# A change to a kernel

A Trainium2 kernel in raw Bass. Each change is traced through the code before it is run; then its result is given, and at the end why.

## The inputs

From the reference program:

~~~python
D_MODEL = 1024
BATCH = 1
SEQ = 1024
DEPTH = 1
SB_HEADS = 8
SB_HEAD_DIM = D_MODEL // SB_HEADS
SB_WIDTH = SB_HEADS * SB_HEAD_DIM
SB_BLOCK = 128
HG_HEADS = 8
HG_KEY_DIM = 128
HG_VAL_DIM = D_MODEL // HG_HEADS
HG_KEY_WIDTH = HG_HEADS * HG_KEY_DIM
HG_VAL_WIDTH = HG_HEADS * HG_VAL_DIM
HG_CHUNK = 64
N_BRANCHES = 2
RMS_EPS = 1e-6
IN_WIDTHS = (SB_WIDTH, SB_WIDTH, SB_WIDTH, SB_WIDTH,
             HG_KEY_WIDTH, HG_KEY_WIDTH, HG_VAL_WIDTH, HG_VAL_WIDTH,
             N_BRANCHES * D_MODEL)
IN_WIDTH = sum(IN_WIDTHS)
kernel_name = "hybrid_stickbreak_hgrn2_gated"
_drawn_inputs = setup_inputs
def setup_inputs(seed: int = 0) -> dict:
    key = jax.random.key(seed)
    ks = jax.random.split(key, 11)
    f32 = jnp.float32
    x = jax.random.normal(ks[0], (BATCH, SEQ, D_MODEL), f32)
    norm_g = 1.0 + 0.02 * jax.random.normal(ks[1], (DEPTH, D_MODEL), f32)
    w_in = jax.random.normal(ks[2], (DEPTH, D_MODEL, IN_WIDTH), f32) * D_MODEL ** -0.5
    b_gate = 0.1 * jax.random.normal(ks[3], (DEPTH, N_BRANCHES * D_MODEL), f32)
    lb_logits = 0.5 * jax.random.normal(ks[4], (DEPTH + 1, HG_HEADS, HG_KEY_DIM), f32)
    hg_norm_g = 1.0 + 0.02 * jax.random.normal(ks[5], (DEPTH, HG_HEADS, HG_VAL_DIM), f32)
    w_sb_proj = jax.random.normal(ks[6], (DEPTH, SB_WIDTH, D_MODEL), f32) * SB_WIDTH ** -0.5
    w_hg_proj = jax.random.normal(ks[7], (DEPTH, HG_VAL_WIDTH, D_MODEL), f32) * HG_VAL_WIDTH ** -0.5
    w_out = jax.random.normal(ks[8], (DEPTH, D_MODEL, D_MODEL), f32) * D_MODEL ** -0.5
    final_norm_g = 1.0 + 0.02 * jax.random.normal(ks[9], (D_MODEL,), f32)
    return {"x": x, "norm_g": norm_g, "w_in": w_in, "b_gate": b_gate, "lb_logits": lb_logits,
            "hg_norm_g": hg_norm_g, "w_sb_proj": w_sb_proj, "w_hg_proj": w_hg_proj,
            "w_out": w_out, "final_norm_g": final_norm_g}
def setup_inputs(seed=0):
    import zlib
    import numpy as np
    out = dict(_drawn_inputs(seed))
    spreads = {}
    factors = {'norm_g': 4.786,
     'b_gate': 4.224,
     'lb_logits': 3.246,
     'hg_norm_g': 8.0,
     'final_norm_g': 2.849}
    for name, (base, spread) in spreads.items():
        noise = np.random.default_rng([zlib.crc32(name.encode()), seed]).standard_normal(out[name].shape)
        drawn = base * np.exp(spread * noise) if base else spread * noise
        out[name] = __import__('jax').numpy.asarray(drawn.astype(out[name].dtype))
    for name, factor in factors.items():
        out[name] = (out[name] * factor).astype(out[name].dtype)
    return out
~~~

## The kernel

This version passes the check below. Parts that the changes do not touch are left out, as marked.

~~~python
from contextlib import ExitStack
import concourse.bass as bass
from concourse import mybir
F32 = mybir.dt.float32
F32R = mybir.dt.float32r
I32 = mybir.dt.int32
ACT = mybir.ActivationFunctionType
ALU = mybir.AluOpType
P = 128
D = 1024
S = 1024
KT = D // P
NT = S // P
HEADS = 8
HALF = S // 2
QUAD = KT // 2
EPS = 1e-6
BELOW_ALL = -1e30
SB_SCALE = float(P) ** -0.5
LEVELS = 7
TAKEN = LEVELS + 4
TAKEN_AT = {3: 7, 4: 9, 5: 11}
MASKED = 5
IDENT_MADE = 2
EARLIER_MADE = 8
CONSTANTS = EARLIER_MADE + 2 * MASKED
SB_Q, SB_K, SB_V, SB_Z, HG_Q, HG_F, HG_I, HG_Z, GATES = range(9)
P1, P6, P7, P5, P2, P3, P4 = range(7)
PRODUCTS = 7
FIRST_ORDER = (P1, P2, P4, P5, P7, P6, P3)
PAIR_BANKS = ((0, 1, 2, 3), (1, 0, 3, 2))
FIRST_BANKS = {P1: 0, P2: 1, P4: 4, P5: 3, P7: 2, P6: 5, P3: 6}
SPLIT_ORDER = (P1, P7, P6, P5, P2, P3, P4)
FIRST_SPLIT_ORDER = (P1, P2, P4, P5, P7, P6, P3)
SPLITS_BEFORE = {s: max(SPLIT_ORDER.index(t) for t in range(s + 1)) + 1 for s in range(PRODUCTS)}
RAW_T7, RAW_T5, RAW_T6, RAW_T4 = range(1, 5)
HEAD_PAIRS = ((SB_Q, SB_K), (SB_V, SB_Z), (HG_Q, HG_F), (HG_I, HG_Z))
QK_PAIR, VZ_PAIR, QF_PAIR, IZ_PAIR, GATE_PAIR = range(5)
N_HEAD_PAIRS = HEADS * len(HEAD_PAIRS)
N_GATE_PANELS = 2 * D // P
N_GATE_PAIRS = N_GATE_PANELS // 2
N_PAIRS = N_HEAD_PAIRS + N_GATE_PAIRS
# ... lines 43 to 52 stand in the diff
OSB_FETCHED = {(1, 3): (0,), (2, 3): (2, 3), (3, 1): (1,), (3, 5): (4,), (4, 3): (5,), (7, 3): (6, 7)}
OSB_TIMES_Z = {2: (0,), 3: (2, 3), 4: (1,), 5: (4,), 6: (5,), 7: (6, 7)}
OSB_GATED = {3: (0,), 4: (2, 3), 5: (1,), 6: (4,), 7: (5, 6, 7)}
OSB_ORDER = (0, 2, 3, 1, 4, 5, 6, 7)
HG_PANEL0 = KT
OUT_PANEL0 = 2 * KT
OUT_COLUMNS = (2, 3, 0, 1, 4, 5, 6, 7)
LAST_HG_PANEL = HG_PANEL0 + KT - 1 + 2
NORM_PIECES = [(i, slice(0, D)) for i in range(NT - 1)] + [(NT - 1, slice(0, HALF)), (NT - 1, slice(HALF, D))]
def out_panel(e):
    return OUT_PANEL0 + e - (1 if e < 2 else 0)
def turn_group(j, part):
    return j if j < 4 else 4 + 2 * (j - 4) + part
TURNS = 12
def score_banks(j):
    n_banks = 1 if j < 4 else 2
    return 4 + (j % 2 if j < 4 else 0), n_banks, (j + 1) * P // n_banks
def need(engine, semaphore, value):
    if isinstance(value, int) and value <= 0:
        return
    engine.wait_ge(semaphore, value)
def products_before(n, s):
    if isinstance(n, int) and n == 0:
        return FIRST_ORDER.index(s) + 1
    return PRODUCTS * n + s + 1
def build(nc, x, norm_g, w_in, b_gate, lb_logits, hg_norm_g, w_sb, w_hg, w_out, final_g, out):
    ctx = ExitStack()
    with ctx:
        def sem(name):
            return ctx.enter_context(nc.semaphore(name))
        KB = 1024
        BLOCK = 4 * KB
        BASE = (nc.sbuf_base + 31) // 32 * 32
        def place(name, offset, free, dt=F32):
            return nc.alloc_sbuf_tensor_at(name, [P] + list(free), dt, offset=BASE + offset)
        OPERAND = 16 * KB
        a_hi = [place(f"a_hi{s}", s * OPERAND, [QUAD, HALF], F32R) for s in range(PRODUCTS)]
        a_lo = [place(f"a_lo{s}", s * OPERAND + 8 * KB, [QUAD, HALF], F32R) for s in range(PRODUCTS)]
        raw_s1 = place("raw_s1", P5 * OPERAND + 8 * KB, [QUAD, HALF])
        raw_a11 = place("raw_a11", P7 * OPERAND + 8 * KB, [QUAD, HALF])
        raw_a22 = place("raw_a22", P6 * OPERAND + 8 * KB, [QUAD, HALF])
        raw_a12 = place("raw_a12", P3 * OPERAND + 8 * KB, [QUAD, HALF])
        raw_a21 = place("raw_a21", P3 * OPERAND, [QUAD, HALF])
        W = PRODUCTS * OPERAND
        w_raw = place("w_raw", W, [2, KT, P])
        w_other = place("w_other", W + 38 * KB + 3 * BLOCK, [2, KT, P])
        b_hi = place("b_hi", W + 8 * KB, [PRODUCTS, QUAD, P], F32R)
        b_lo = place("b_lo", W + 22 * KB, [PRODUCTS, QUAD, P], F32R)
        b_sum = place("b_sum", W + 22 * KB, [PRODUCTS, QUAD, P])
        t2 = place("t2", W + 36 * KB, [QUAD, P])
        w_hi = place("w_hi", W + 8 * KB, [4, KT, P], F32R)
        w_lo = place("w_lo", W + 24 * KB, [4, KT, P], F32R)
        REST = W + 38 * KB
        def block_at(i):
            return REST + i * BLOCK + (32 if i > 12 else 0) + (32 if i > 14 else 0)
        u2 = place("u2", block_at(0), [HALF])
        u3 = place("u3", block_at(0) + 2 * KB, [HALF])
        z_out = place("z_out", block_at(1), [S])
        v_tok = place("v_tok", block_at(2), [NT, P])
        k_hi = place("k_hi", block_at(3), [S], F32R)
        k_lo = place("k_lo", block_at(4), [S], F32R)
        k_raw = place("k_raw", block_at(4), [S])
        q_hi = place("q_hi", block_at(5), [S], F32R)
        q_lo = place("q_lo", block_at(6), [S], F32R)
        q_raw = place("q_raw", block_at(6), [S])
        o_sb = place("o_sb", block_at(6), [S])
        hq = place("hq", block_at(7), [S])
        hk = place("hk", block_at(8), [S])
        sq_lo = place("sq_lo", block_at(8), [S], F32R)
        forget = place("forget", block_at(9), [S])
        sq_hi = place("sq_hi", block_at(9), [S], F32R)
        i_tok = place("i_tok", block_at(10), [NT, P])
        beta = [place("beta0", block_at(11), [S]), place("beta1", block_at(13), [S])]
        kappa = [place("kappa0", block_at(12), [S + 1]), place("kappa1", block_at(14), [S + 1])]
        wT = place("wT", block_at(15), [NT, P])
        quad_hi = place("quad_hi", block_at(11), [S], F32R)
        qk_hi = place("qk_hi", block_at(12), [S], F32R)
        quad_raw = place("quad_raw", block_at(13), [S])
        quad_lo = place("quad_lo", block_at(13), [S], F32R)
        pair_hi = place("pair_hi", block_at(14), [HALF], F32R)
        pair_raw = place("pair_raw", block_at(14) + 2 * KB, [HALF])
        pair_lo = place("pair_lo", block_at(14) + 2 * KB, [HALF], F32R)
        turn_in = place("turn_in", block_at(15), [S])
# ... lines 136 to 214 left out
        product_done = sem("product_done")
# ... lines 216 to 236 left out
        pv_done = sem("pv_done")
# ... lines 238 to 315 left out
        def pair_bank(n, s):
            r1, r6, r7, r5 = PAIR_BANKS[n % 2]
            return banks[:, {P1: r1, P6: r6, P7: r7, P5: r5, P2: r1, P3: r5, P4: r7}[s], :]
# ... lines 319 to 325 left out
        def _(sp):
# ... lines 327 to 330 left out
            def load_pair(n, columns):
                if isinstance(n, int) and n == 1:
                    sp.wait_ge(w_ready, PRODUCTS)
# ... lines 334 to 435 left out
        def _(pool):
# ... lines 437 to 473 left out
            def split(n, order, s, raw):
                place_in = order.index(s) + 1
                pool.wait_ge(hi_ready, PRODUCTS * n + place_in)
# ... lines 477 to 487 left out
            def freed(n, s):
                pool.wait_ge(product_done, products_before(n - 1, s))
# ... lines 490 to 492 left out
            split(0, FIRST_SPLIT_ORDER, P2, raw_block(1, 0))
# ... lines 494 to 499 left out
            for i, (dst, s) in enumerate(((raw_a11, P1), (raw_a12, P2))):
# ... lines 501 to 505 left out
            def prepare(n, raw=w_raw, loaded=w_loaded, count=None):
# ... lines 507 to 518 left out
                freed(n, P2)
                split(n, SPLIT_ORDER, P2, raw_block(1, 0, raw))
# ... lines 521 to 533 left out
            for t in range(HG_PANEL0 + KT - 1):
                if t < 2:
                    pool.wait_ge(product_done, PRODUCTS * (N_PAIRS - 1) + (P7 if t == 0 else P2) + 1)
# ... lines 537 to 543 left out
        def _(act):
# ... lines 545 to 556 left out
            def raw_operand(s, raw=w_raw):
                return {P1: raw_block(0, 0, raw), P2: raw_block(1, 0, raw), P3: raw_block(1, 1, raw), P4: part_of(b_sum, P4),
# ... lines 559 to 565 left out
            def split(n, s, raw=w_raw, loaded=w_loaded, count=None):
# ... lines 567 to 570 left out
                act.wait_ge(product_done, products_before(n - 1, s))
# ... lines 572 to 577 left out
            split_first(P2)
            act.wait_ge(ng_in, 16)
            for k in range(KT):
                act.wait_ge(xT_done, k + 1)
                nc.scalar.activation(a_hi[P1 if k < QUAD else P2][:, k % QUAD, :], xT_bank(k), ACT.Copy,
# ... lines 583 to 599 left out
            def take_c11(n, dst):
                copy(halfs(dst, 0), pair_bank(n, P1)).then_inc(first_taken, 1)
            def copy_p1(pair, n):
                act.wait_ge(product_done, PRODUCTS * n + 1)
                act.wait_ge(block_taken, 5 * n - 2)
                copy(u3[:, :], pair_bank(pair, P1)).then_inc(p1_copied, 1)
            def pair_point(pair, n, p, next_raw=(), last=False):
# ... lines 607 to 609 left out
                following = {6: P1, 7: P7, 9: P6, 10: P5, 11: P2, 12: P3}
# ... lines 611 to 617 left out
                act.wait_ge(first_taken, 4 * h + 1)
                copy(q_hi[:, :], q_raw[:, :]).then_inc(q_hi_ready, 1)
            def take_tokens(dst, done):
                for g, bank in enumerate((attended, turned)):
                    act.wait_ge(tok_done, done + (g + 1))
                    copy(dst[:, 4 * g:4 * g + 4, :].rearrange("p t e -> p (t e)"), bank).then_inc(tok_ready, 1)
            def take_turned(h, j, part):
                g = turn_group(j, part)
                first = 4 * part
                n = min(4, j + 1 - first)
                act.wait_ge(wtr_done, 12 * h + g + 1)
                need(act, pv_done, 8 * h + j)
                copy(wT[:, first:first + n, :].rearrange("p t e -> p (t e)"), turned[:, 0:n * P]).then_inc(wT_ready, 1)
            def sigmoids(h, j):
                n = (j + 1) * P
                act.wait_ge(qk_done, 8 * h + j + 1)
                bank, n_banks, m = score_banks(j)
                score = banks[:, bank:bank + n_banks, 0:m]
                def keys(t):
                    return t[:, S - n:S].rearrange("p (c m) -> p c m", c=n_banks)
                nc.scalar.activation(keys(beta[j % 2]), score, ACT.Sigmoid, scale=SB_SCALE)
                nc.scalar.activation(keys(kappa[j % 2]), score, ACT.Sigmoid, scale=-SB_SCALE).then_inc(sig_done, 1)
            def finish_sb(h, b):
                act.wait_ge(pv_done, 8 * h + 4 * b + 4)
                copy(halfs(o_sb, b), attended).then_inc(sb_taken, 1)
            def attend_hg(a, u):
                if u in (6, 7):
                    size = 1 << (u - 1)
                    act.wait_ge(hs_done, TAKEN * a + u + 4)
                    chunks = scT[:, :].rearrange("p (n t) -> p n t", n=NT)
                    half = halfs(hb, (u + 1) % 2).rearrange("p (n t) -> p n t", n=NT)
                    for first in range(0, P, 2 * size):
                        last = copy(chunks[first:first + size, :, first + size:first + 2 * size],
                                    half[first:first + size, :, first // 2:first // 2 + size])
                    last.then_inc(hs_copied, 1)
                if u == 8:
                    act.wait_ge(ktr_done, a + 1)
                    act.wait_ge(decayed, 8 * a + 8)
                    for cols in (slice(0, HALF), slice(HALF, S - P)):
                        copy(forget[:, cols], hb[:, cols]).then_inc(kt_ready, 1)
                if u == 11:
                    act.wait_ge(ho_done, a + 1)
                    for b in range(2):
                        nc.scalar.activation(halfs(scT, b), halfs(hb, b), ACT.Square).then_inc(sq_done, 1)
                        nc.scalar.activation(halfs(sq_hi, b), halfs(hb, b), ACT.Square).then_inc(sq_hi_ready, 1)
                if u == 12:
                    act.wait_ge(hn_done, a + 1)
                    for b in range(2):
                        nc.scalar.activation(halfs(scT, b), (turned, attended)[b], ACT.Sqrt, bias=EPS).then_inc(rms_done, 1)
            def high_part(h, i):
                hi, raw, made = ((qk_hi, scT, 1), (pair_hi, pair_raw, 2), (quad_hi, quad_raw, 4))[i]
                act.wait_ge(product_made, 4 * h + made)
                if i == 2:
                    act.wait_ge(wtr_done, TURNS * h + turn_group(6, 1) + 1)
                nc.scalar.activation(hi[:, :], raw[:, :], ACT.Copy, scale=float(P)).then_inc(part_hi, 1)
            def first_half(h, attend):
                a = h - 1
                for u in range(POINTS):
                    pair, p = u // PAIR_POINTS, u % PAIR_POINTS
                    n = 4 * h + pair
                    if not (isinstance(h, int) and h == 0 and pair == 0 and p == 1):
                        pair_point(pair, n, p)
                    if u == 9 and (not isinstance(h, int) or h > 0):
                        act.wait_ge(product_done, PRODUCTS * n + P2 + 1)
                        need(act, sb_stored, 16 * h)
                        take_c11(pair, q_raw)
                    if u == PAIR_POINTS + 9:
                        act.wait_ge(product_done, PRODUCTS * n + P2 + 1)
                        need(act, tok_done, 4 * h)
                        take_c11(pair, turn_in)
                    if u == 12:
                        k_split(h)
                    if u == 14:
                        q_split(h)
                    if attend:
                        if u == I_AT:
                            take_tokens(i_tok, 4 * a + 2)
                        if u in HG_AT:
                            attend_hg(a, HG_AT[u])
            def second_half(h):
# ... lines 698 to 705 stand in the diff
                        need(act, hg_stored, 16 * h)
                        take_c11(pair, hq)
                    if u == PAIR_POINTS + 9:
                        act.wait_ge(product_done, PRODUCTS * n + P2 + 1)
                        act.wait_ge(pv_done, 8 * h + 8)
                        take_c11(pair, turn_in)
# ... lines 712 to 718 stand in the diff
                    if u == 13:
                        act.wait_ge(block_taken, 5 * (4 * h + 2) + 4)
                        nc.scalar.activation(forget[:, :], forget[:, :], ACT.Sigmoid).then_inc(hf_sig, 1)
                        act.wait_ge(hf_sig, h + 1)
                        nc.scalar.activation(forget[:, :], forget[:, :], ACT.Identity, scale=one_m_lb[:, bass.ds(h, 1)],
                                             bias=lb[:, bass.ds(h, 1)]).then_inc(forget_ready, 1)
                        act.wait_ge(forget_ready, h + 1)
                        nc.scalar.activation(hk[:, :], forget[:, :], ACT.Identity, scale=-1.0, bias=1.0).then_inc(hk_ready, 1)
                    if u == 15:
                        act.wait_ge(block_taken, 5 * (4 * h + 2) + 5)
                        act.wait_ge(first_taken, 4 * h + 3)
                        need(act, hg_norm, h)
                        nc.scalar.activation(scT[:, :], hq[:, :], ACT.Sigmoid).then_inc(hq_sig, 1)
                    if u in FINISH_AT:
                        finish_sb(h, FINISH_AT[u])
                    if u in HIGH_AT:
                        high_part(h, HIGH_AT[u])
            act.wait_ge(product_done, 1)
            copy(u3[:, :], banks[:, FIRST_BANKS[P1], :]).then_inc(p1_copied, 1)
            first_half(0, False)
            second_half(0)
            with act.Fori(0, HEADS - 1) as i:
                first_half(i + 1, True)
                second_half(i + 1)
            def make_gate(g, i, cols, src):
                return nc.scalar.activation(gate_out[i][:, cols], src, ACT.Sigmoid, bias=bg[:, 2 * g + i:2 * g + i + 1])
            def finish_gate(g):
                act.wait_ge(block_taken, 5 * (N_HEAD_PAIRS + g) + 5)
                make_gate(g, 0, slice(HALF, S), gate_out[0][:, HALF:S]).then_inc(gate_made[0], 1)
            def fetch_osb(e):
                act.dma_start(osb_raw[e][:, :], osb_d[e]).then_inc(osb_loads(e)[0], 16)
                act.dma_start(osb_z[e][:, :], z_d[e]).then_inc(osb_loads(e)[0], 16)
            def osb_sigmoid(e):
                act.wait_ge(osb_times_z, OSB_ORDER.index(e) + 1)
                nc.scalar.activation(osb_z[e][:, :], osb_z[e][:, :], ACT.Sigmoid).then_inc(osb_sig_done, 1)
            def osb_high(e):
                act.wait_ge(osb_gated, OSB_ORDER.index(e) + 1)
                copy(osb_hi[e][:, :], osb_raw[e][:, :]).then_inc(osb_hi_ready, 1)
            def fetch_ohg(e):
                act.dma_start(ohg_raw[e][:, :], ohg_d[e]).then_inc(ohg_loads(e)[0], 16)
                act.dma_start(z_in[e % 2][:, :], hz_d[e]).then_inc(ohg_loads(e)[0], 16)
            def gate_ohg(e):
                act.wait_ge(*ohg_loads(e))
                nc.scalar.activation(ohg_sig[e][:, :], z_in[e % 2][:, :], ACT.Sigmoid).then_inc(ohg_sig_done, 1)
            def split_panel(t, hi):
                act.wait_ge(panel_loaded[t % 2], 16 * (t // 2) + 16)
                copy(hi, w_raw[:, t % 2, :, :]).then_inc(panel_hi, 1)
            for g in range(N_GATE_PAIRS):
                n = N_HEAD_PAIRS + g
                done = PRODUCTS * n
                final = g == N_GATE_PAIRS - 1
                for p in range(PAIR_POINTS):
                    u = p + PAIR_POINTS * g
                    if p == 0 and g > 0:
                        finish_gate(g - 1)
                    pair_point(n, n, p, () if final else gate_raw(g + 1), final)
                    if u == I_AT:
                        take_tokens(i_tok, 4 * (HEADS - 1) + 2)
                    if g < 2 and u in HG_AT:
                        attend_hg(HEADS - 1, HG_AT[u])
                    if p == 9:
                        act.wait_ge(product_done, done + P2 + 1)
                        if g == 0:
                            act.wait_ge(z_stored, 16 * 2 * HEADS)
                        else:
                            act.wait_ge(gate_stored[0], 16 * g)
                        make_gate(g, 0, slice(0, HALF), pair_bank(n, P1)).then_inc(first_taken, 1)
                    if p == 12:
                        act.wait_ge(block_taken, 5 * n + 4)
                        make_gate(g, 1, slice(0, S), gate_out[1][:, :]).then_inc(gate_made[1], 1)
                    for e in OSB_FETCHED.get((g, p), ()):
                        if e == 0:
                            act.wait_ge(sb_stored, 16 * HEADS)
                            act.wait_ge(z_stored, 16 * 2 * HEADS)
                        if e == 1:
                            act.wait_ge(hg_stored, 16 * HEADS)
                        if e == 6:
                            act.wait_ge(product_done, done + P1 + 1)
                        fetch_osb(e)
                    if p == 9:
                        for e in OSB_TIMES_Z.get(g, ()):
                            osb_sigmoid(e)
                    if p == 7 and not final:
                        for e in OSB_GATED.get(g, ()):
                            osb_high(e)
                    if final and p in (7, 11, 12):
                        osb_high({7: 5, 11: 6, 12: 7}[p])
                    if final and p == 8:
                        split_panel(0, w_hi[:, 0, :, :])
            finish_gate(N_GATE_PAIRS - 1)
            for i in range(2):
                act.wait_ge(gate_stored[i], 16 * N_GATE_PAIRS)
            def fetch_gate(t):
                for b in range(2):
                    if t > 0:
                        act.wait_ge(gated, 2 * (t - 1) + b + 1)
                    else:
                        act.wait_ge(raw_sum, 4 * N_PAIRS)
                    act.dma_start(gate_in[:, b, :], halfs(gate_d[t], b)).then_inc(gate_loaded[b], 16)
            act.wait_ge(product_done, PRODUCTS * N_PAIRS)
# ... lines 819 to 859 left out
        def _(dve):
# ... lines 861 to 874 left out
            for k in range(KT):
                low_part(P1 if k < QUAD else P2, k, k, k + 1)
# ... lines 877 to 900 left out
            def take(n, taken, products, dst, bank, other):
                dve.wait_ge(product_done, PRODUCTS * n + products)
# ... lines 903 to 924 left out
            def take_c21(pair, n, h=None):
                dst = (q_raw, turn_in, hq, turn_in, gate_out[0])[pair]
# ... lines 927 to 932 left out
                if pair == IZ_PAIR:
                    dve.wait_ge(pv_done, 8 * h + 8)
# ... lines 935 to 1132 left out
            dve.wait_ge(product_done, 2)
            tt(halfs(q_raw, 0), first_bank(P2), u3[:, :], ALU.add).then_inc(first_taken, 1)
            dve.wait_ge(product_done, FIRST_ORDER.index(P6) + 1)
# ... lines 1136 to 1142 left out
            dve.wait_ge(product_done, PRODUCTS)
# ... lines 1144 to 1157 left out
            dve.wait_ge(pv_done, 8 * HEADS)
# ... lines 1159 to 1273 left out
        def _(pe):
# ... lines 1275 to 1287 left out
            def product_waits(n, s):
                if s == P1:
                    pe.wait_ge(w_ready, PRODUCTS * n + 1)
                if s == P6:
                    pe.wait_ge(w_ready, PRODUCTS * n + SPLITS_BEFORE[P6])
                    need(pe, first_taken, n)
                if s == P7:
                    pe.wait_ge(w_ready, PRODUCTS * n + SPLITS_BEFORE[P7])
                    need(pe, block_taken, 5 * (n - 1) + 4)
                if s == P5:
                    pe.wait_ge(w_ready, PRODUCTS * n + SPLITS_BEFORE[P5])
                    pe.wait_ge(block_taken, 5 * n)
                if s == P2:
                    pe.wait_ge(w_ready, PRODUCTS * n + SPLITS_BEFORE[P2])
                    pe.wait_ge(block_taken, 5 * n + 1)
                if s == P3:
                    pe.wait_ge(w_ready, PRODUCTS * n + SPLITS_BEFORE[P3])
                    pe.wait_ge(block_taken, 5 * n + 3)
                if s == P4:
                    pe.wait_ge(w_ready, PRODUCTS * n + SPLITS_BEFORE[P4])
            def project(parity, n, p):
# ... lines 1309 to 1312 left out
                if p % 2 == 1:
                    last.then_inc(product_done, 1)
            def tile(t, n):
                return t[:, n * P:(n + 1) * P]
            def turn_tokens():
                for bank, first in ((attended, 0), (turned, 4)):
                    for i in range(4):
                        last = nc.tensor.transpose(tile(bank, i), tile(turn_in, first + i), ident[:, :])
# ... lines 1321 to 1334 left out
            def turn(h, j, part):
                g = turn_group(j, part)
                pe.wait_ge(w_done, 8 * h + j + 1)
                if j == 0:
                    pe.wait_ge(tok_ready, 4 * h + 2)
                need(pe, wT_ready, TURNS * h + g)
                n = (j + 1) * P
                for i in range(4 * part, min(4 * part + 4, j + 1)):
                    last = nc.tensor.transpose(tile(turned, i % 4), beta[j % 2][:, S - n + i * P:S - n + (i + 1) * P], ident[:, :])
                last.then_inc(wtr_done, 1)
            def attend_sb(h, j):
                pe.wait_ge(wT_ready, TURNS * h + turn_group(j, 1 if j >= 4 else 0) + 1)
                if j == 0:
                    pe.wait_ge(tok_ready, 4 * h + 2)
                if j == 4:
                    pe.wait_ge(sb_taken, 2 * h + 1)
                for i in range(j + 1):
                    last = mm(tile(attended, j % 4), v_tok[:, i, :], wT[:, i, :], start=i == 0, stop=i == j)
                last.then_inc(pv_done, 1)
# ... lines 1354 to 1356 left out
                    return mm(bank, mean_w[:, :], lo, start=False, stop=True)
                if u == 0:
                    pe.wait_ge(sums_ready, 3 * a + 1)
                    pe.wait_ge(sig_done, 8 * a + 8)
                    pe.wait_ge(sb_taken, 2 * a + 2)
                    pe.wait_ge(wT_ready, TURNS * a + TURNS)
                    sum_up(halfs(hb, 0), halfs(qk_hi, 0), halfs(qk_lo, 0))
                    sum_up(halfs(hb, 1), halfs(qk_hi, 1), halfs(qk_lo, 1)).then_inc(hs_done, 1)
                    pe.wait_ge(sums_ready, 3 * a + 2)
                    sum_up(attended, pair_hi[:, :], pair_lo[:, :]).then_inc(hs_done, 1)
                    pe.wait_ge(sums_ready, 3 * a + 3)
                    sum_up(turned, halfs(quad_hi, 1), halfs(quad_lo, 1)).then_inc(hs_done, 2)
                if u == 1:
                    pe.wait_ge(hs_taken, TAKEN * a + 1)
                    sum_up(halfs(hb, 0), halfs(quad_hi, 0), halfs(quad_lo, 0)).then_inc(hs_done, 2)
                if 3 <= u <= LEVELS:
                    size = 1 << (u - 1)
                    pe.wait_ge(grown, 14 * a + 2 * (u - 1))
                    pe.wait_ge(hs_taken, TAKEN * a + TAKEN_AT.get(u - 2, 6))
                    half = halfs(hb, (u + 1) % 2)
                    for n in range(NT):
                        if size >= 32:
                            for first in range(0, P, 2 * size):
                                keys = slice(n * P + first, n * P + first + size)
                                queries = slice(keys.stop, keys.stop + size)
                                column = n * 64 + first // 2
                                last = mm(half[first:first + size, column:column + size], hk[:, keys], hq[:, queries],
                                          start=True, stop=True)
                        else:
                            for first in range(0, P, 32):
                                odd = tile(hq, n)[:, first:first + 32].rearrange("p (i two b) -> p i two b", two=2, b=size)[:, :, 1, :]
                                last = mm(half[first:first + 32, n * 16:(n + 1) * 16].rearrange("p (i b) -> p i b", b=size),
                                          tile(hk, n)[:, first:first + 32], odd, start=True, stop=True)
                    last.then_inc(hs_done, 1)
                if u == 8:
                    pe.wait_ge(grown, 14 * a + 14)
                    pe.wait_ge(hs_taken, TAKEN * a + TAKEN)
                    pe.wait_ge(hs_copied, 2 * a + 2)
                    for n in range(NT - 1):
                        last = nc.tensor.transpose(tile(hb, n), tile(hk, n), ident[:, :])
                    last.then_inc(ktr_done, 1)
                if u == 9:
                    pe.wait_ge(kt_ready, 2 * a + 2)
                    pe.wait_ge(tok_ready, 4 * a + 4)
                    for n in range(NT - 1):
                        last = mm(tile(hb, n), tile(forget, n), i_tok[:, n, :], start=True, stop=True)
                    last.then_inc(kv_done, 1)
                if u == 11:
                    pe.wait_ge(state_step, 7 * a + 7)
                    for n in range(NT):
                        last = mm(tile(hb, n), i_tok[:, n, :], tile(scT, n), start=True, stop=n == 0)
                        if n:
                            last = mm(tile(hb, n), tile(hk, n - 1), tile(hq, n), start=False, stop=True)
                    last.then_inc(ho_done, 1)
                if u == 12:
                    pe.wait_ge(sq_split, 2 * a + 2)
                    for b, bank in enumerate((turned, attended)):
                        mm(bank, mean_w[:, :], halfs(sq_hi, b), start=True, stop=False)
                        last = mm(bank, mean_w[:, :], halfs(sq_lo, b), start=False, stop=True)
                    last.then_inc(hn_done, 1)
            def turn_inputs(a):
                pe.wait_ge(block_taken, 5 * (4 * a + 3) + 5)
                pe.wait_ge(first_taken, 4 * a + 4)
                pe.wait_ge(hs_taken, TAKEN * a + 4)
                turn_tokens()
            def turn_values(h):
                pe.wait_ge(block_taken, 5 * (4 * h + 1) + 5)
                pe.wait_ge(first_taken, 4 * h + 2)
                need(pe, rms_done, 2 * h)
                turn_tokens()
            def hg_pieces(a, u):
                if u == I_AT:
                    turn_inputs(a)
                if u in HG_AT:
                    attend_hg(a, HG_AT[u])
            def first_half(h):
                for u in range(POINTS):
                    pair = u // PAIR_POINTS
                    project(pair, 4 * h + pair, u % PAIR_POINTS)
                    hg_pieces(h - 1, u)
# ... lines 1437 to 1453 stand in the diff
                    last = turn_x(i, k)
                    if i == 3:
                        last.then_inc(xT_done, 1)
            def first_product(s):
                pe.wait_ge(w_ready, FIRST_SPLIT_ORDER.index(s) + 1)
                if s in (P5, P7, P6, P3):
                    pe.wait_ge(s_ready, {P5: 1, P7: 2, P6: 3, P3: 4}[s])
                multiply(banks[:, FIRST_BANKS[s], :], s, range(QUAD), True,
                         {P1: 0, P2: QUAD, P4: KT}.get(s)).then_inc(product_done, 1)
            pe.wait_ge(a_ready, QUAD)
            first_product(P1)
            first_product(P2)
            pe.wait_ge(xn_ready, NT)
            for k in range(KT):
                need(pe, a_raw_ready, k - 5)
                for i in range(4, NT):
                    last = turn_x(i, k)
                last.then_inc(xT_done, 1)
            for s in FIRST_ORDER[2:]:
                first_product(s)
            pe.wait_ge(const_made, CONSTANTS)
            pe.wait_ge(rounded, 2)
            pe.wait_ge(first_taken, 1)
            pe.wait_ge(block_taken, 1)
            for p in range(PAIR_POINTS):
                project(1, 1, p)
            second_half(0)
            with pe.Fori(0, HEADS - 1) as i:
                first_half(i + 1)
                second_half(i + 1)
            for g in range(N_GATE_PAIRS):
                for p in range(PAIR_POINTS):
                    project(g, N_HEAD_PAIRS + g, p)
                    if g < 2:
                        hg_pieces(HEADS - 1, PAIR_POINTS * g + p)
            def branch_panel(t, c, first, hi, lo, panel=None, by_tile=False):
                pe.wait_ge(panel_ready, t + (first + 1) if panel is None else panel + 1)
                for b in range(2):
                    if isinstance(t, int) and t + first == 0:
                        pe.wait_ge(block_taken, 5 * N_PAIRS - 4)
                        if b == 1:
                            pe.wait_ge(first_taken, N_PAIRS)
                    else:
                        pe.wait_ge(gated, 2 * t + (2 * first + b - 1))
                    for k in range(KT):
                        if by_tile and b == 0:
                            pe.wait_ge(osb_split, max(OSB_ORDER.index(i) for i in range(k + 1)) + 1)
                        for z, (w, o) in enumerate(((w_hi, hi), (w_hi, lo), (w_lo, hi))):
                            last = mm(pj[b], w[:, c, k, :], halfs(o[k], b), start=k == 0 and z == 0, stop=k == KT - 1 and z == 2)
                    last.then_inc(panel_done, 1)
            branch_panel(0, 0, 0, osb_hi, osb_lo, by_tile=True)
            branch_panel(1, 1, 0, osb_hi, osb_lo)
            with pe.Fori(0, KT // 2 - 1) as i:
                branch_panel(2 * i + 2, 0, 0, osb_hi, osb_lo)
                branch_panel(2 * i + 3, 1, 0, osb_hi, osb_lo)
            pe.wait_ge(ohg_split, KT)
            with pe.Fori(0, KT // 2 - 1) as i:
                branch_panel(2 * i, 0, KT, ohg_hi, ohg_lo)
                branch_panel(2 * i + 1, 1, KT, ohg_hi, ohg_lo)
            branch_panel(KT - 2, 0, KT, ohg_hi, ohg_lo)
            branch_panel(KT - 1, 1, KT, ohg_hi, ohg_lo, LAST_HG_PANEL)
            def out_group(g, first, n):
                c, i = g // NT, g % NT
                hi, lo = (w_hi, w_lo) if c == 0 else (wo_hi, wo_lo)
                dst = out_bank(g)[:, first * P:(first + n) * P].rearrange("p (g e) -> p g e", g=n)
                for k in range(KT):
                    for z, (y, w) in enumerate(((y_hi, hi), (y_lo, hi), (y_hi, lo))):
                        last = mm(dst, tile(y[k], i), w[:, first:first + n, k, :], start=k == 0 and z == 0, stop=k == KT - 1 and z == 2)
                return last
            pe.wait_ge(y_ready, 2 * KT - 1)
            for g in range(2):
                out_group(g, 2, 2)
            pe.wait_ge(panel_ready, OUT_PANEL0 + 4)
            for g in range(2):
                out_group(g, 0, 2).then_inc(out_done, 1)
            for g in range(2, 2 * NT):
                if g == NT // 2:
                    pe.wait_ge(y_ready, 2 * KT)
                if g == NT:
                    pe.wait_ge(panel_ready, OUT_PANEL0 + KT)
# ... lines 1534 to 1547 left out
~~~

## The check

Each version is built for the chip and then run in the instruction-level simulator with its race detector on. The run must end, and the outputs must be finite and agree with the reference within bounds. A version can fail by a data race, a semaphore race, a deadlock, NaN or inf, wrong values, a read of memory that it has not written, or a refusal by the build. The simulator fills memory that was never written with NaN and refuses most reads of bytes that still belong to an earlier tile.

## Change 1, to the kernel above

~~~diff
--- before.py
+++ after.py
@@ -43,10 +43,10 @@
 POINTS = 4 * PRODUCTS
 PAIR_POINTS = 2 * PRODUCTS
 QK_AT = {0: 0, 2: 1, 4: 2, 6: 3, 8: 4, 11: 5, 14: 6, 17: 7}
-TURN_AT = {3: (0, 0), 5: (1, 0), 7: (2, 0), 9: (3, 0), 12: (4, 0), 13: (4, 1), 15: (5, 0), 16: (5, 1),
-           18: (6, 0), 19: (6, 1), 21: (7, 0), 22: (7, 1)}
-PV_AT = {4: 0, 6: 1, 8: 2, 10: 3, 14: 4, 17: 5, 20: 6, 23: 7}
-FINISH_AT = {10: 0, 23: 1}
+TURN_AT = {4: (0, 0), 6: (1, 0), 8: (2, 0), 11: (3, 0), 13: (4, 0), 14: (4, 1), 16: (5, 0), 17: (5, 1),
+           19: (6, 0), 20: (6, 1), 22: (7, 0), 23: (7, 1)}
+PV_AT = {6: 0, 8: 1, 11: 2, 13: 3, 16: 4, 19: 5, 22: 6, 24: 7}
+FINISH_AT = {13: 0, 24: 1}
 HIGH_AT = {19: 0, 22: 1, 25: 2}
 V_AT, I_AT = 1, 5
 HG_AT = {1: 0, 3: 1, 6: 3, 9: 4, 12: 5, 14: 6, 17: 7, 19: 8, 21: 9, 23: 11, 26: 12}
@@ -698,8 +698,6 @@
                 for u in range(POINTS):
                     pair, p = u // PAIR_POINTS + 2, u % PAIR_POINTS
                     n = 4 * h + pair
-                    if u in TURN_AT and TURN_AT[u][1] == 0:
-                        take_turned(h, *TURN_AT[u])
                     pair_point(pair, n, p)
                     if u == 9:
                         act.wait_ge(product_done, PRODUCTS * n + P2 + 1)
@@ -712,7 +710,7 @@
                     if u == V_AT:
                         take_tokens(v_tok, 4 * h)
                         sigmoids(h, 0)
-                    if u in TURN_AT and TURN_AT[u][1] == 1:
+                    if u in TURN_AT:
                         take_turned(h, *TURN_AT[u])
                     if QK_AT.get(u, 0) > 0:
                         sigmoids(h, QK_AT[u])
@@ -1437,17 +1435,15 @@
             def second_half(h):
                 for u in range(POINTS):
                     pair = u // PAIR_POINTS + 2
-                    if u in TURN_AT and TURN_AT[u][1] == 0 and TURN_AT[u][0] >= 4:
-                        turn(h, *TURN_AT[u])
                     project(pair, 4 * h + pair, u % PAIR_POINTS)
                     if u == V_AT:
                         turn_values(h)
-                    if u in TURN_AT and not (TURN_AT[u][1] == 0 and TURN_AT[u][0] >= 4):
+                    if u in PV_AT:
+                        attend_sb(h, PV_AT[u])
+                    if u in TURN_AT:
                         turn(h, *TURN_AT[u])
                     if u in QK_AT:
                         scores(h, QK_AT[u])
-                    if u in PV_AT:
-                        attend_sb(h, PV_AT[u])
             for i in range(4):
                 pe.wait_ge(xn_ready, i + 1)
                 for k in range(KT):
~~~

### Trace

Step 1. The hunks in order.
- Constants: `TURN_AT`, `PV_AT` and `FINISH_AT` are moved later. `QK_AT` and `HIGH_AT` stay. Touched: PE transposes into `turned`, matmuls into `attended`, ACT copies into `wT` and `o_sb`, and semaphores `wtr_done`, `wT_ready`, `pv_done`, `sb_taken`.
- ACT `second_half`, first place: the early `take_turned` for part 0, ahead of `pair_point`, is removed.
- ACT `second_half`, second place: `if u in TURN_AT:` now takes every part after the `u == 9`, `u == PAIR_POINTS + 9` and `V_AT` blocks.
- PE `second_half`: the turns ahead of `project` are removed. Within a point the order becomes project, `turn_values`, `attend_sb`, `turn`, `scores`.

Step 2. The new PE order, as u: work.
- 0: scores 0. 1: turn_values. 2: scores 1. 4: turn 0, scores 2.
- 6: pv 0, turn 1, scores 3. 8: pv 1, turn 2, scores 4. 11: pv 2, turn 3, scores 5.
- 13: pv 3, turn (4,0). 14: turn (4,1), scores 6. 16: pv 4, turn (5,0). 17: turn (5,1), scores 7.
- 19: pv 5, turn (6,0). 20: turn (6,1). 22: pv 6, turn (7,0). 23: turn (7,1). 24: pv 7.

Step 3. Can `sigmoids(h, j)` overwrite `beta[j % 2]` while turn j-2 still reads it? The only wait printed inside it is `act.wait_ge(qk_done, 8 * h + j + 1)`, which covers turn j-2 if that is issued on PE before scores j. The pairs are turn 0 at 4 with scores 2 at 4, turn 1 at 6 with scores 3 at 6, turn 2 and scores 4 at 8, turn 3 and scores 5 at 11, turn (4,1) and scores 6 at 14, and turn (5,1) and scores 7 at 17. In each shared point `turn` stands above `scores`. The Trainium skill's TensorE page says that matmuls start and complete in program order, and a transpose is a matmul in transpose mode. So `qk_done` reaching j+1 implies that the earlier transposes have ended. Closed, given that `scores` increments `qk_done` on its matmul, a line left out.

Step 4. Is `wT` overwritten while a PV reads it, or `turned` while ACT copies it? `take_turned` has `need(act, pv_done, 8 * h + j)`, so block j is copied only after PV j-1. `turn` has `need(pe, wT_ready, TURNS * h + g)`, so the bank is refilled only after group g-1 has been copied. For h=0, j=4, part 0: g=4, turn waits for `wT_ready` 4, and the copy waits for `wtr_done` 5 and `pv_done` 4. PV 3 precedes turn (4,0) at u=13 on PE. These are full semaphore edges that a shift of positions does not weaken.

Step 5. Does `attended` stay safe around the finish? PV 4 at PE u=16 waits `sb_taken, 2 * h + 1`. ACT `finish_sb(h, 0)` at u=13 waits `pv_done` 8h+4, met by PV 3 at PE u=13. ACT reaches it after `take_turned(4,0)` in the same point. That copy needs turn (4,0), which PE issues at u=13 after PV 3. No cycle appears in these printed lines, and PV 0 still waits `tok_ready` 4h+2.

Step 6. The copies of mid-loop parts, h=0, against ACT order.
- u=4: `take_turned(0,0)` makes `wT_ready` 1. PE at u=6 needs 1 for PV 0 and 1 for turn 1.
- u=16 and 17: `take_turned(5,0)` and `(5,1)` make 7 and 8. PV 5 at PE u=19 needs `turn_group(5,1)+1` = 8.
- u=19 and 20: groups 8 and 9 make 9 and 10. PV 6 at PE u=22 needs 10.
- u=22: `take_turned(7,0)` is group 10 and makes 11. It waits `pv_done` 7, which PV 6 at PE u=22 supplies.
The last group, (7,1), remains. It is group 11, must make 12, and is now placed at u=23.

Step 7. What else does ACT do at u=23? `PAIR_POINTS = 2 * PRODUCTS` is 14, so `u == PAIR_POINTS + 9` is u=23. That block stands above the `V_AT` block and the `TURN_AT` line:
`act.wait_ge(pv_done, 8 * h + 8)` then `take_c11(pair, turn_in)`.
The wait has a reason: `turn_in` and `wT` are both placed at `block_at(15)`, so PV 7 must have read `wT` first. Only below it comes `if u in TURN_AT: take_turned(h, *TURN_AT[u])` with (7,1).

For h=0 ACT stops at u=23 until `pv_done` is 8. The eighth increment is made by `attend_sb(0, 7)`, at PE u=24, after
`pe.wait_ge(wT_ready, TURNS * h + turn_group(j, 1 if j >= 4 else 0) + 1)`.
`turn_group(7, 1)` = 4 + 2·3 + 1 = 11, so the wait is for 12. At that time `wT_ready` is 11, as Step 6 counted. The twelfth increment belongs to `take_turned(0,7,1)`, queued on ACT behind the wait for `pv_done` 8. ACT waits for PV 7, and PV 7 waits for ACT.

Step 8. Can anything break that cycle? In the printed code `pv_done` is incremented only by `last.then_inc(pv_done, 1)` in `attend_sb`, eight per head, and `wT_ready` only by `take_turned`. ScalarE's queue is strict FIFO by the Trainium skill's PSUM page, and the wait stands in ACT's own instruction stream, so the copy cannot overtake it. Before the change (7,1) stood at u=22, ahead of the u=23 block, and PV 7 at PE u=23 could then run. The new table moves the copy into the very point where the wait precedes it. The cycle depends on no timing.

Step 9. Remaining places, briefly. `FINISH_AT` 24 and `HIGH_AT` 25 on ACT lie past the stop and are never reached. VectorE's `if pair == IZ_PAIR` wait for `pv_done, 8 * h + 8` also stays unmet, so DVE stops there too. The gate section has no turns. No operand, shape or allocation is changed, so the build has nothing new to refuse.

Step 10. The forecast. Steps 3 to 5 found every moved access held by a printed semaphore or by PE order, save what left-out lines carry. The certain fault is that of Step 7. In head 0 at u=23, ACT waits for `pv_done` 8 while PE waits for `wT_ready` 12, and each is supplied only past the other's wait. It should be met on every schedule, in the first `second_half`, before any output is written. The expected failure is a deadlock.

Verdict before the run: it deadlocks (chance of passing: 2 in 100).

### Result

The version deadlocked.

~~~text
DeadlockException: Deadlock detected!
simulate(): machine quiescent with 43 timeline(s) still parked — deadlock:
  core 0 I-1231: parked on SemWait { wait: SyncWait { sync_type: semaphore, id: 152, ant_name: Some("pv_done"), wait_mode: sem_ge_imm, wait_value: Some(8), wait_reg: None }, receive_overhead_ns: 8 }
  core 0 I-2440: parked on SemWait { wait: SyncWait { sync_type: semaphore, id: 156, ant_name: Some("part_hi"), wait_mode: sem_ge_imm, wait_value: Some(3), wait_reg: None }, receive_overhead_ns: 7 }
  core 0 I-251: parked on SemWait { wait: SyncWait { sync_type: semaphore, id: 131, ant_name: Some("block_taken"), wait_mode: sem_ge_imm, wait_value: Some(19), wait_reg: None }, receive_overhead_ns: 0 }
  core 0 I-4145: parked on SemWait { wait: SyncWait { sync_type: semaphore, id: 151, ant_name: Some("wT_ready"), wait_mode: sem_ge_imm, wait_value: Some(12), wait_reg: None }, receive_overhead_ns: 29 }
[cut]
~~~

## Trying a fix

Step 7 found this. `pv_done` 8 is ACT's wait at u=23, and `wT_ready` 12 is PE's in PV 7. The list is cut. The repair must put copy (7,1) ahead of ACT's wait; moving the `TURN_AT` block keeps every table and the wait that protects `wT`.

~~~diff
--- before.py
+++ after.py
@@ -700,4 +700,6 @@
                     n = 4 * h + pair
                     pair_point(pair, n, p)
+                    if u in TURN_AT:
+                        take_turned(h, *TURN_AT[u])
                     if u == 9:
                         act.wait_ge(product_done, PRODUCTS * n + P2 + 1)
@@ -711,6 +713,4 @@
                         take_tokens(v_tok, 4 * h)
                         sigmoids(h, 0)
-                    if u in TURN_AT:
-                        take_turned(h, *TURN_AT[u])
                     if QK_AT.get(u, 0) > 0:
                         sigmoids(h, QK_AT[u])
~~~

At u=23 ACT now needs only `wtr_done` 12 and `pv_done` 7, both supplied by PE before PV 7. The copy gives `wT_ready` 12, PV 7 gives `pv_done` 8, and ACT proceeds. PE had already passed project 24 when it parked. No other `TURN_AT` point meets the blocks crossed. The remaining risk is a later head or a left-out DVE or Pool wait tied to the old positions, which the deadlock in head 0 could hide. Chance of passing: 86 in 100.

The patched version passed the check.

The run confirms that the copy of (7,1), now above ACT's u=23 wait, ends the deadlock in the simulator's check; the patched version was not run on a chip. The patch cures the fault and keeps the change's tables and PE order. It gives up ACT taking the c11 half ahead of that copy. "ACT now needs only" holds for `take_turned`; the waits of `pair_point` are left out, so there the forecast guessed.

## Why change 1 failed

On an in-order queue, a wait must not stand ahead of work that its own increment depends on. Here the copy of (7,1) feeds PV 7, whose increment the block `if u == PAIR_POINTS + 9:` awaits. The rule comes from the code plus the Trainium skill's PSUM page, strict FIFO for ScalarE. A chip should hang too, by inference.

The trace in hindsight. Step 9's "so DVE stops there too" is not borne out. The message still shows a wait for `block_taken` 19, which is 5·3+4, while the `finish_gate` and `turn_inputs` waits place the c21 half at 5n+5. VectorE therefore likely stopped before `take_c21` of pair 3, probably at the `part_hi` wait; both rest on left-out lines.

Steps 6 and 7 decided the case, and their counts hold.

PE parked in PV 7, so it had passed the waits of the `project` call at u=24. The trace did not count those, and the `block_taken` lines on VectorE are partly left out.

Step 3 rested on the left-out `scores` body for `qk_done`. The patched version keeps the moved tables and the PE order, so in the simulator the closings of Steps 3 to 5 hold.

To carry over. When table entries move work to other loop points on an in-order queue, list each wait that now stands ahead of the moved work and did not before, in its new point or in any point it has crossed, and check whether that wait's increment depends, directly or through another engine, on the moved work itself.
